# A change to a kernel

A Trainium2 kernel in raw Bass. Each change is traced through the code before it is run; then its result is given, and at the end why.

## The inputs

From the reference program:

~~~python
D_MODEL = 1024
BATCH = 1
SEQ = 256
DEPTH = 1
N_META = 16
S5_GROUP = 16
S5_GROUPS = 32
S5_WIDTH = S5_GROUP * S5_GROUPS
S5_STATE = 64
DT_MIN = 0.001
DT_MAX = 0.1
HG_HEADS = 4
HG_HEAD_DIM = 128
HG_WIDTH = HG_HEADS * HG_HEAD_DIM
CHUNK = 64
N_BRANCH = 2
IN_WIDTH = S5_WIDTH + 4 * HG_WIDTH + N_BRANCH * D_MODEL
IN_SPLITS = (S5_WIDTH, S5_WIDTH + HG_WIDTH, S5_WIDTH + 2 * HG_WIDTH,
             S5_WIDTH + 3 * HG_WIDTH, S5_WIDTH + 4 * HG_WIDTH)
N_EXPERTS = 32
TOP_K = 4
D_EXPERT = D_MODEL
SWIGLU_ALPHA = 1.702
SWIGLU_LIMIT = 7.0
MOE_BLOCK = 256
EPS = 1e-6
kernel_name = "hybrid_s5_hgrn2_moe_meta"
~~~

The reference program's inputs, by name, type and shape:

~~~text
x: float32 [1, 256, 1024]
meta_tokens: float32 [16, 1024]
norm1_gain: float32 [1, 1024]
w_in: float32 [1, 1024, 4608]
s5_lambda_re: float32 [1, 32, 64]
s5_lambda_im: float32 [1, 32, 64]
s5_log_dt: float32 [1, 32]
s5_b_re: float32 [1, 32, 64, 16]
s5_b_im: float32 [1, 32, 64, 16]
s5_c_re: float32 [1, 32, 16, 64]
s5_c_im: float32 [1, 32, 16, 64]
s5_d: float32 [1, 32, 16]
s5_w_glu: float32 [1, 512, 512]
hgrn_lb_logits: float32 [2, 512]
hgrn_norm_gain: float32 [1, 512]
w_branch_s5: float32 [1, 512, 1024]
w_branch_hgrn: float32 [1, 512, 1024]
w_out: float32 [1, 1024, 1024]
norm2_gain: float32 [1, 1024]
w_router: float32 [1, 1024, 32]
b_router: float32 [1, 32]
w_gate_up: float32 [1, 32, 1024, 2048]
b_gate_up: float32 [1, 32, 2048]
w_down: float32 [1, 32, 1024, 1024]
b_down: float32 [1, 32, 1024]
final_norm_gain: float32 [1024]
~~~

## The kernel

This version passes the check below. Parts that the changes do not touch are left out, as marked.

~~~python
from contextlib import ExitStack
import numpy as np
import concourse.bass as bass
from concourse import mybir
F32 = mybir.dt.float32
I32 = mybir.dt.int32
U32 = mybir.dt.uint32
ALU = mybir.AluOpType
ACT = mybir.ActivationFunctionType
AX = mybir.AxisListType.X
P = 128
META, SEQ = 16, 256
TOK = META + SEQ
D = 1024
KD = D // P
# ... lines 16 to 20 left out
TT = SEQ // P
E = 32
TOPK = 4
SLOTS = 64
EXTRA = 20
ITEMS = E + EXTRA
UP, DOWN = 4, 2
PIECES = UP + DOWN
# ... lines 29 to 35 stand in the diff
LEVELS = [64, 32, 16, 8, 4, 2, 1]
MAGIC = 1.5 * 2.0 ** 23
TWO_PI = 6.2831850
# ... lines 39 to 42 left out
C_IS = C_IE + E
C_GC = C_IS + SLOTS
# ... lines 45 to 48 left out
def shape_constants():
# ... lines 50 to 60 left out
    c[:, C_IS:C_IS + SLOTS] = np.arange(SLOTS)
# ... lines 62 to 68 left out
def build(nc, a, out):
    with ExitStack() as ctx:
        def sb(name, shape, dt=F32):
            return ctx.enter_context(nc.sbuf_tensor(name, shape, dt))
        def sem(name):
            return ctx.enter_context(nc.semaphore(name))
        ringf = sb("ring", [P, RING * PC])
        cst = sb("cst", [P, C_ALL])
# ... lines 77 to 85 stand in the diff
        zero_c = sb("zero_c", [P, 4])
        rout = sb("rout", [P, 1400])
        ix = sb("ix", [P, TT, 8], U32)
        idx = sb("idx", [1, ITEMS + 4], I32)
        def at(t, lo, *dims):
            n = int(np.prod(dims))
            v = t[:, lo:lo + n]
            if len(dims) == 1:
                return v
            names = "abcd"[:len(dims)]
            return v.rearrange("p (%s) -> p %s" % (" ".join(names), " ".join(names)),
                               **{k: d for k, d in zip(names, dims)})
        gatesf, w_mix = mixed[:, 0:2 * KD * SEQ], mixed[:, 2 * KD * SEQ:14336]
        gates = gatesf.rearrange("p (a b) -> p a b", a=2 * KD)
        BEYOND = 6144
        def home(place, n=1):
            if HOME[place] < RING:
                return ringf[:, HOME[place] * PC:(HOME[place] + n) * PC]
            lo = BEYOND + (HOME[place] - RING) * PC
            return mixed[:, lo:lo + n * PC]
# ... lines 106 to 109 left out
        iota_s = cst[:, C_IS:C_IS + SLOTS]
        L0 = 6 * PC
        xnT = at(ringf, L0, KD, TOK)
        uT = at(ringf, L0 + 2176, KW, TOK)
        v_m = ringf[0:META, L0 + 3264:L0 + 3264 + W5]
        L1 = 7 * PC
        v_a = at(ringf, L1, TT, W5)
        ogT = at(ringf, L1 + 1024, KW, SEQ)
        blk = at(ringf, L1 + 2048, 4, 4, P)
        win = [at(ringf, s * 4096, KD, 512) for s in range(2)]
        qT = at(ringf, 2 * PC, KW, SEQ)
        kT = at(ringf, 2 * PC + 1024, KW, TOK)
# ... lines 122 to 127 stand in the diff
        NT = TOK
        work = [at(ringf, B0 + i * NT, NT) for i in range(17)]
        turns, rnd, frac = work[0:2], work[2:4], work[4:6]
# ... lines 131 to 142 left out
        xsq = [at(ringf, H0 + 4096, D), at(ringf, H0 + 1536, D)]
        xs = [at(ringf, H0 + 4096, D), at(ringf, H0 + 5120, D)]
# ... lines 145 to 162 left out
        dec = [at(ringf, M0 + 4672, 1024), at(ringf, 2 * PC + 3072, 1024)]
        tmpl = at(rout, 512, 8, 64)
        khTm = rout[0:META, 0:W5]
# ... lines 166 to 195 stand in the diff
        lg, ex, mask = ([rout[:, 64 * j + 32 * t:64 * j + 32 * t + E] for t in range(TT)] for j in range(3))
        mx = [rout[:, 320 + 8 * t:328 + 8 * t] for t in range(TT)]
        nmx = [rout[:, 336 + t:337 + t] for t in range(TT)]
        den = [rout[:, 338 + t:339 + t] for t in range(TT)]
        ixf = [rout[:, 340 + 4 * t:344 + 4 * t] for t in range(TT)]
# ... lines 201 to 210 left out
        islot = at(rout, 1152, TT, ITEMS + 2)
        iwt = at(rout, 1264, TT, ITEMS + 2)
        slot, wt = ([table[:, t, 0:E] for t in range(TT)] for table in (islot, iwt))
        s = {}
        for n in """consts xload0 xload1 meta rows ident_in gain1_in gain1_turned gain1_ready s5rows bload cload glu_w branch5_w branchh_w out_w expert_rows
                    router_w router_b lastgain win0 win0_rest win1 out_stored
                    ones_set u_moved xs_ready turned_x xnT_ready turned_m
                    rows_turned s5rows_turned s5cols_ready s5r_exp s5r_ang s5r_sin s5r_v
                    bz_ready b_turned b_laid c_turned c_laid
                    proj proj_free bu bu_free ph rounded sines xs5 ysum
                    gelu_in gelu_sig g5_ready glu_mm glu_sig q_sig og_sig logf
# ... lines 222 to 228 stand in the diff
                    ct_mm ct_ready ysl_ready comb0 comb1 piece_used w_last xgs_ready xg_turned
                    grow_in down_bias
                    acol dch ach w_gate w_up ohb_ready h_turned hT_ready w_pickw var_in root_out""".split():
            s[n] = sem(n)
        landed = [sem(f"landed{i}") for i in range(PLACES)]
        x_d = a["x"].rearrange("b (t p) d -> p (b t) d", p=P)
        win_d = a["w_in"].rearrange("l (k p) n -> p (l k) n", p=P)
        gu_d = a["w_gate_up"].rearrange("l e (i p u j) n -> p (l e i) u (j n)", i=UP // 2, p=P, u=2)
        gu2_d = a["w_gate_up"].rearrange("l e (i p j) n -> p (l e i) (j n)", i=UP // 2, p=P)
        dn_d = a["w_down"].rearrange("l e (p i q) n -> p (l e) i (q n)", i=DOWN, p=P)
        dn2_d = a["w_down"].rearrange("l e (p q) n -> p (l e) (q n)", p=P)
        GROUPS = [0, 2, 1, 3, 4, 5, 6, 7, 8]
        NG = len(GROUPS)
        V_GROUP = 3
        SUM_PARTS = (NG, 0)
# ... lines 244 to 251 stand in the diff
            else:
# ... lines 253 to 259 stand in the diff
        LAST_ALONE = ALONE - UP - PIECES
# ... lines 261 to 267 stand in the diff
                return q * (16 * ROUND * PIECES // PLACES) + turns
# ... lines 269 to 275 stand in the diff
        @block.sync
        def _(sp):
            for t in range(TT):
                sp.dma_start(x[:, t, :], x_d[:, t, :]).then_inc(s["xload%d" % t], 16)
            for n in range(NG):
# ... lines 281 to 295 left out
                    sp.dma_start(w_glu, a["s5_w_glu"].rearrange("l (k p) n -> p (l k) n", p=P)).then_inc(s["glu_w"], 16)
                if n == 4:
                    sp.dma_start(w_b5, a["w_branch_s5"].rearrange("l (k p) n -> p (l k) n", p=P)).then_inc(s["branch5_w"], 16)
# ... lines 299 to 332 stand in the diff
            def load_more(q, lo, hi, last=False):
                e = None
                for r in range(lo, hi):
                    if e is None or r % PIECES == 0:
# ... lines 337 to 358 stand in the diff
            nc.gpsimd.memset(ones[:, :], 1.0).then_inc(s["ones_set"], 1)
            pr = lambda n, k: a[n].rearrange("l (k p) -> (l k) p", p=P)
            pool.dma_start(xm[:, :], a["meta_tokens"]).then_inc(s["meta"], 16)
            pool.dma_start(prow[0:8, :], pr("norm2_gain", 8)).then_inc(s["rows"], 16)
            pool.dma_start(prow[8:16, :], pr("hgrn_lb_logits", 8)).then_inc(s["rows"], 16)
            pool.dma_start(prow[16:20, :], pr("hgrn_norm_gain", 4)).then_inc(s["rows"], 16)
            pool.dma_start(grow[:, :], a["norm2_gain"].rearrange("l (i c) -> (l i) c", c=4 * P)).then_inc(s["grow_in"], 16)
            pool.dma_start(prow[20:24, :], a["s5_d"].rearrange("l (k g) h -> (l k) (g h)", k=4)).then_inc(s["rows"], 16)
# ... lines 367 to 373 left out
        def _(act):
            n_ach = [0]
            def link(ins):
                n_ach[0] += 1
                ins.then_inc(s["ach"], 1)
                act.wait_ge(s["ach"], n_ach[0])
            def f(o, i, fn, **k):
                return nc.scalar.activation(o, i, fn, **k)
            act.dma_start(small[0:ST, 0:2], a["s5_log_dt"].rearrange("l (i g) -> (l i) g", g=2)).then_inc(s["s5rows"], 16)
            act.dma_start(cst[:, 0:P], a["shape_consts"][:, 0:P]).then_inc(s["ident_in"], 16)
            act.dma_start(grow1[:, :], a["norm1_gain"].rearrange("l (k p) -> (l k) p", p=P)).then_inc(s["gain1_in"], 16)
# ... lines 385 to 389 left out
            def mean_root(v, n):
                return f(v, v, ACT.Sqrt, scale=1.0 / D, bias=zero_c[0:n, 2:3])
            nc.scalar.preload_act_table(ACT.Sqrt)
            act.wait_ge(s["var_in"], 1)
            mean_root(small[:, 4:5], P).then_inc(s["root_out"], 1)
            act.wait_ge(s["xload1"], 16)
            link(f(xsq[1], x[:, 1, :], ACT.Square, accum_out=small[:, 5:6]))
            mean_root(small[:, 5:6], P).then_inc(s["root_out"], 1)
            act.wait_ge(s["meta"], 16)
            link(f(xmn, xm[:, :], ACT.Square, accum_out=small[0:META, 8:9]))
            mean_root(small[0:META, 8:9], META).then_inc(s["root_out"], 1)
            act.wait_ge(s["s5rows"], 48)
            f(s5r[:, 2, :].rearrange("p (g n) -> p g n", g=2), small[0:ST, 0:2].unsqueeze(2).to_broadcast([ST, 2, 64]), ACT.Exp)\
# ... lines 403 to 405 left out
            for k in range(4, KD):
                last = f(xnT[:, k, META + P:META + 2 * P], ps[3][:, (k - 4) * P:(k - 3) * P], ACT.Identity, scale=gain1[:, k:k + 1])
# ... lines 408 to 411 left out
            f(s5w[:, 6, :], s5c[:, 1, :], ACT.Sin, scale=TWO_PI).then_inc(s["s5r_sin"], 1)
            f(s5w[:, 7, :], s5c[:, 1, :], ACT.Sin, scale=TWO_PI / 2).then_inc(s["s5r_sin"], 1)
            def turns_of(i):
                if i >= 2:
                    act.wait_ge(s["rounded"], i - 1)
                link(f(turns[i % 2], steps, ACT.Identity, scale=s5c[:, 1, i:i + 1]))
                f(rnd[i % 2], turns[i % 2], ACT.Identity, bias=zero_c[:, 3:4]).then_inc(s["ph"], 1)
            def sines_of(i):
# ... lines 420 to 426 left out
                f(cosT[i % 2], absf, ACT.Sin, scale=-TWO_PI, bias=zero_c[:, 1:2]).then_inc(s["sines"], 1)
            n_proj = [0]
            def proj_copy(dst, rows=P):
# ... lines 430 to 432 left out
                f(dst, ps[n % 2][0:rows, 0:dst.free_size()], ACT.Copy).then_inc(s["proj_free"], 1)
# ... lines 434 to 450 left out
            for c in range(2):
                for g in range(2):
                    last = f(cz[:, c, :, g * 64:(g + 1) * 64], cn[:, c], ACT.Identity,
                             scale=cst[:, C_GC + 2 * c + g:C_GC + 2 * c + g + 1])
            last.then_inc(s["c_ready"], 1)
            next_proj()
            for i in range(ST):
# ... lines 458 to 468 left out
                if i == 0:
                    act.wait_ge(s["c_turned"], 1)
                    for c in range(2):
                        last = f(blk[:, 2 + c, :, :], ps[6 + c][:, :].rearrange("p (a n) -> p a n", a=4), ACT.Copy)
# ... lines 473 to 475 left out
                if i == ST - 2:
                    act.wait_ge(s["acol"], 1)
                    link(f(small[:, 20:24], small[:, 16:20], ACT.Sigmoid, scale=-1.0))
                    f(small[:, 24:28], small[:, 20:24], ACT.Identity, scale=-1.0, bias=ones[:, 0:1])
                    link(f(kT, kT, ACT.Sigmoid))
                    for h in range(HEADS):
                        last = f(kT[:, h, :], kT[:, h, :], ACT.Identity, scale=small[:, 24 + h:25 + h], bias=small[:, 20 + h:21 + h])
# ... lines 483 to 486 left out
            f(kc.rearrange("p (a n) -> p a n", a=KW), kT[:, :, META:TOK], ACT.Identity, scale=-1.0, bias=ones[:, 0:1])
            act.wait_ge(s["logf"], 1)
            f(kT[:, :, 0:META], kT[:, :, 0:META], ACT.Identity, scale=-1.0, bias=ones[:, 0:1]).then_inc(s["kc_ready"], 1)
# ... lines 490 to 499 left out
            f(yt, yt, ACT.Sigmoid, scale=GELU_C).then_inc(s["gelu_sig"], 1)
# ... lines 501 to 522 left out
            for b in range(2):
                act.wait_ge(s["ms_mm"], b + 1)
                f(oms[:, 512 * b:512 * b + 512], ps[6 + b][:, :], ACT.Sqrt, scale=1.0 / P, bias=zero_c[:, 2:3])\
                    .then_inc(s["rms_out"], 1)
            def lay_sum(n, t, lo, hi, bank):
# ... lines 528 to 553 stand in the diff
            combine_parts(0)
            def one_item(w):
                act.wait_ge(s["gate_in"], w + 1)
                f(sgm, gt, ACT.Sigmoid, scale=1.702).then_inc(s["gate_sg"], 1)
                lay_gathered(w + 1, 2)
                combine_parts(w + 1)
                act.wait_ge(s["piece_used"], (w + 1) * PIECES)
                f(ysl, ps[2][:, :], ACT.Copy).then_inc(s["ysl_ready"], 1)
# ... lines 562 to 569 left out
            f(sgm, gt, ACT.Sigmoid, scale=1.702).then_inc(s["gate_sg"], 1)
            combine_parts(n_items)
            act.wait_ge(s["piece_used"], n_items * PIECES)
            f(ysl, ps[2][:, :], ACT.Copy).then_inc(s["ysl_ready"], 1)
            nc.scalar.preload_act_table(ACT.Sqrt)
            for t in range(TT):
                act.wait_ge(s[("comb0", "comb1")[t]], n_items + 1)
                link(f(squares, banks[3 - t][:, :], ACT.Square, accum_out=small[:, 40 + t:41 + t]))
                f(small[:, 40 + t:41 + t], small[:, 40 + t:41 + t], ACT.Sqrt, scale=1.0 / D, bias=zero_c[:, 2:3])\
                    .then_inc(s["root_out"], 1)
        @block.tensor
        def _(pe):
            def mm(o, l, r, start, stop):
                return nc.tensor.matmul(o, l, r, start=start, stop=stop, skip_group_check=True)
            def tr(o, i, n=P):
                return nc.tensor.transpose(o, i, ident[0:n, 0:n])
            def keep_warm(n, bank=2):
                for _ in range(n):
                    mm(ps[bank][:, 0:P], ones[:, :], ones[:, :], True, True)
# ... lines 589 to 592 left out
            tr(ps[6][:, 0:8], grow1[:, :], 8).then_inc(s["gain1_turned"], 1)
            for t in range(TT):
                pe.wait_ge(s["xs_ready"], t + 1)
                for k in range(KD):
                    last = tr(ps[2 * t + k // 4][:, (k % 4) * P:(k % 4 + 1) * P], xs[t][:, k * P:(k + 1) * P])
# ... lines 598 to 600 left out
            for k in range(KD):
                last = tr(ps[5][:, k * META:(k + 1) * META], xmn[:, k * P:(k + 1) * P], META)
# ... lines 603 to 605 left out
            for j in range(3):
                last = tr(ps[4][:, j * ST:(j + 1) * ST], s5r[:, j, :], ST)
# ... lines 608 to 610 left out
            def proj_tile(n, m):
                q = n_proj[0]
                n_proj[0] += 1
                if (n, m) == SUM_PARTS:
                    pe.wait_ge(s["proj_free"], PROJ.index((V_GROUP, 2)) + 1)
                    mm(ps[q % 2][0:META, :], cst[:, C_SEL:C_SEL + META], v_parts, True, True).then_inc(s["proj"], 1)
# ... lines 617 to 624 left out
                for k in range(KD):
# ... lines 626 to 628 left out
                    elif g == V_GROUP:
                        lo, hi = ((META, META + P), (META + P, TOK))[m]
                        last = mm(ps[q % 2][0:hi - lo, :], xnT[:, k, lo:hi], win[n % 2][:, k, :], k == 0, k == KD - 1)
                    else:
                        lo = 0 if g in (0, 2) else META
# ... lines 634 to 663 left out
            pe.wait_ge(s["rows"], 64)
# ... lines 665 to 719 left out
            def glu(b):
                for m in (2 * b, 2 * b + 1):
                    for k in range(KW):
                        last = mm(ps[6 + b][:, (m % 2) * SEQ:(m % 2 + 1) * SEQ], w_glu[:, k, m * P:(m + 1) * P], g5[:, k, :],
# ... lines 724 to 740 left out
            for h in range(HEADS):
                hs = slice(h * P, (h + 1) * P)
                mm(ps[6][:, hs], khTm[:, hs], v_m[:, hs], h == 0, h == 3)
            for h in range(HEADS):
                hs = slice(h * P, (h + 1) * P)
                last = mm(ps[7][:, hs], khT[:, h, :], v_a[:, 0, hs], h == 0, h == 3)
# ... lines 747 to 752 left out
            for h in range(HEADS):
                for c in range(TT):
                    j = 2 * h + c
                    o = ps[4 + j // 4][:, (j % 4) * P:(j % 4 + 1) * P]
                    mm(o, (st0, st1)[c][:, h, :], qe[:, j * P:(j + 1) * P], j % 4 == 0, False)
                    last = mm(o, v_a[:, c, h * P:(h + 1) * P], stot[:, j, :], False, j % 4 == 3)
            last.then_inc(s["o_mm"], 1)
            def branch(br, m):
                w, y = ((w_b5, y5), (w_bh, yh))[br]
                b, j = m // 2, m % 2
                for k in range(KW):
                    last = mm(ps[4 * br + b][:, j * SEQ:(j + 1) * SEQ], w[:, k, m * P:(m + 1) * P], y[:, k, :],
# ... lines 765 to 773 left out
            for b in range(2):
                mm(ps[6 + b][:, :], ones[:, :], o2[:, 512 * b:512 * b + 512], True, True).then_inc(s["ms_mm"], 1)
            for m in range(2, KD):
# ... lines 777 to 779 left out
            for m in range(KD):
                branch(1, m)
            def times_w_out(t, lo, hi, bank):
# ... lines 783 to 789 stand in the diff
                for k in range(lo, hi):
                    last = tr(ps[bank][:, (k - lo) * P:(k - lo + 1) * P], x[:, t, k * P:(k + 1) * P])
                last.then_inc(s["sum_turned"], 1)
            def logits(t, lo, hi, ready):
                pe.wait_ge(s["sumT_ready"], ready)
                for k in range(lo, hi):
                    last = mm(ps[(1, 5)[t]][:, 0:E], sumT[:, k, t * P:(t + 1) * P], wrt[:, k, :], k == 0, k == KD - 1)
                return last
            def add_bias(b):
                for h in range(2):
                    rows = slice(E * (2 * b + h), E * (2 * b + h + 1))
                    last = mm(ps[b][SLOTS * h:SLOTS * (h + 1), :], ohb[rows, :], bgu[rows, :], True, False)
# ... lines 802 to 811 stand in the diff
            times_w_out(1, 0, 512, 2)
            turn_sum(2, 0, 4, 8, 5)
            times_w_out(1, 512, 768, 3)
            pe.wait_ge(s["wrt_ready"], 1)
            logits(0, 0, 8, 2).then_inc(s["logit_mm"], 1)
# ... lines 817 to 821 left out
            logits(1, 2, 4, 3)
            pe.wait_ge(s["mask_ready"], 1)
            mm(ps[1][:, 64:64 + E], tri, mask[0], True, True).then_inc(s["rank_mm"], 1)
# ... lines 825 to 831 stand in the diff
            mm(ps[5][:, 64:64 + E], tri, mask[1], True, False)
            mm(ps[5][:, 64:64 + E], ones[:, :], mask[0], False, True).then_inc(s["rank_mm"], 1)
            for t in range(TT):
                last = mm(ps[3][0:E, 0:1], mask[t], ones[:, 0:1], t == 0, t == TT - 1)
            last.then_inc(s["rank_mm"], 1)
            pe.wait_ge(s["expert_rows"], 64)
# ... lines 838 to 844 stand in the diff
                pe.wait_ge(s["cnt_ready"], 1)
                pe.wait_ge(s["ysl_ready"], 2)
                mm(ps[2][0:E, 0:1], tri[0:E, 0:E], cx, True, True)
                mm(ps[2][0:1, 1:2], ones[0:E, 0:1], cx, True, True).then_inc(s["start_mm"], 1)
            def slots_in_rows():
                pe.wait_ge(s["slot_ready"], 1)
                pe.wait_ge(s["count_ready"], 1)
                for t in range(TT):
                    tr(ps[2][0:E, t * P:(t + 1) * P], slot[t])
                    last = tr(ps[2][0:E, (2 + t) * P:(3 + t) * P], wt[t])
                last.then_inc(s["tr_mm"], 1)
            def further_items():
# ... lines 857 to 859 left out
                for t in range(TT):
                    o = ps[2][:, P * t:P * (t + 1)]
                    mm(o[:, 0:EXTRA], slT[:, t * P:(t + 1) * P], further, True, False)
                    mm(o[:, 0:EXTRA], neg, ohc, False, True)
                    mm(o[:, 64:64 + EXTRA], wtT[:, t * P:(t + 1) * P], further, True, True)
                mm(ps[2][0:1, 2 * P:2 * P + EXTRA], cst[0:E, C_PI:C_PI + 1], further, True, True).then_inc(s["item_mm"], 1)
            def gather(w, bank):
# ... lines 867 to 879 stand in the diff
                for t in range(TT):
                    last = tr(ps[3][:, t * P:(t + 1) * P], pickw[:, t, :, :].rearrange("p a b -> p (a b)"))
                last.then_inc(s["ct_mm"], 1)
            def add_last(w, first=False):
                pe.wait_ge(s["ct_ready"], w + 1)
                pe.wait_ge(s["ysl_ready"], w + 1)
                for t, sm in ((0, "comb0"), (1, "comb1")):
                    for b in range(2):
# ... lines 888 to 894 stand in the diff
                w = m if q is None else pe.snap(q * ROUND + m)
                last_item = last_round and m == HEAD + ROUND - 1
# ... lines 897 to 906 stand in the diff
                    add_bias(0)
                    add_bias(1).then_inc(s["ohb_used"], 1)
                for i in range(UP):
                    piece = place(i).rearrange("p (j b c h x) -> p j b h c x", j=2, b=2, h=2, x=8)
                    for j in range(2):
                        for b in range(2):
                            for h in range(2):
                                last = mm(ps[b][SLOTS * h:SLOTS * (h + 1), :], xgT[:, i % 2, j, i // 2, :], piece[:, j, b, h, :, :],
                                          False, i == UP - 1 and j == 1)
                    last.then_inc(s["piece_used"], 1)
                    if q is None and i == 1 and m >= HEAD + ROUND - 4:
# ... lines 918 to 922 left out
                    if q is None and m == 2 and i == 0:
# ... lines 924 to 931 left out
                for c in range(4):
                    last = tr(ps[3][:, c * P:(c + 1) * P], up.rearrange("p (c q) -> p q c", q=4)[:, c, :])
                last.then_inc(s["h_turned"], 1)
                if not last_item:
                    turn_gathered(on(w + 1), 1)
                pe.wait_ge(s["hT_ready"], w + 1)
                for i in range(DOWN):
                    piece = place(UP + i)
                    for c in range(4):
                        for h in range(2):
                            last = mm(ps[2][SLOTS * h:SLOTS * (h + 1), :], hT[:, c, i, :],
                                      piece[:, c * D + 512 * h:c * D + 512 * h + 512], i == 0 and c == 0, i == DOWN - 1 and c == 3)
                    last.then_inc(s["piece_used"], 1)
                    if i == 0:
                        turn_last(on(w + 2))
            for m in range(HEAD + ROUND):
                item(m)
            pe.wait_ge(s["count_ready"], 1)
            n_rounds = pe.value_load(idx[0:1, ITEMS + 2:ITEMS + 3], min_val=(E - HEAD) // ROUND, max_val=(ITEMS - HEAD) // ROUND)
            last_round = pe.value_load(idx[0:1, ITEMS + 3:ITEMS + 4], min_val=(E - HEAD) // ROUND - 1, max_val=(ITEMS - HEAD) // ROUND - 1)
            with pe.Fori(1, last_round) as q:
                for m in range(HEAD, HEAD + ROUND):
                    item(m, q)
            for m in range(HEAD, HEAD + ROUND):
                item(m, last_round, True)
            add_last(n_rounds * ROUND + HEAD)
        @block.vector
        def _(dve):
            n_dch = [0]
            V = nc.vector
            def link(ins):
                n_dch[0] += 1
                ins.then_inc(s["dch"], 1)
                dve.wait_ge(s["dch"], n_dch[0])
            def tt(o, i0, i1, op):
                return V.tensor_tensor(out=o, in0=i0, in1=i1, op=op)
            def ts(o, i, s1, s2, op0, op1=None):
                return V.tensor_scalar(o, i, s1, s2, op0, op1) if op1 is not None else V.tensor_scalar(o, i, s1, None, op0)
            def stt(o, i0, sc, i1, op0, op1):
                return V.scalar_tensor_tensor(out=o, in0=i0, scalar=sc, in1=i1, op0=op0, op1=op1)
            def wide(col, n):
                return col.unsqueeze(2).to_broadcast([col.shape[0], col.shape[1], n])
            MU, AD, SU = ALU.mult, ALU.add, ALU.subtract
# ... lines 975 to 987 left out
            V.tensor_tensor_reduce(xsq[0], x[:, 0, :], x[:, 0, :], 1.0, 0.0, MU, AD, small[:, 4:5]).then_inc(s["var_in"], 1)
            scaled(1, small[:, 4:5], small[:, 6:7], xs[0], x[:, 0, :]).then_inc(s["xs_ready"], 1)
# ... lines 990 to 992 left out
            scaled(2, small[:, 5:6], small[:, 7:8], xs[1], x[:, 1, :]).then_inc(s["xs_ready"], 1)
            lay_turned(0, 0)
            scaled(3, small[0:META, 8:9], small[0:META, 9:10], xmn, xm).then_inc(s["xm_ready"], 1)
# ... lines 996 to 1015 left out
            ts(turn, turn, -0.5, None, ALU.max).then_inc(s["s5r_ang"], 1)
# ... lines 1017 to 1044 left out
            def fraction(i):
# ... lines 1046 to 1048 left out
                stt(frac[i % 2], rnd[i % 2], MAGIC, turns[i % 2], SU, SU).then_inc(s["rounded"], 1)
# ... lines 1050 to 1067 left out
            tt(small[:, 16:20], pcol[:, 20:24], pcol[:, 16:20], SU).then_inc(s["acol"], 1)
# ... lines 1069 to 1074 left out
            for i in range(ST):
# ... lines 1076 to 1107 left out
                tt(xim[i % 8], rot[1][:, z], rot[3][:, z], AD).then_inc(s["xs5"], 1)
# ... lines 1109 to 1176 left out
            for h in range(HEADS):
                last = stt(ogT[:, h, :], ogT[:, h, :], pcol[:, 24 + h:25 + h], osg[:, h, :], MU, MU)
# ... lines 1179 to 1207 left out
            for h in range(HEADS):
                last = stt(st1[:, h, :], st0[:, h, :], eb[:, h * SEQ + P - 1:h * SEQ + P], ps[7][:, h * P:(h + 1) * P], MU, AD)
# ... lines 1210 to 1215 left out
            def merge(br, b):
                dve.wait_ge(s["gate_sig"], 2 * br + 2)
                dve.wait_ge(s["br_mm"], 8 * br + 2 * b + 2)
                return tt((mrg[:, 2 * b:2 * b + 2, :], gates[:, KD + 2 * b:KD + 2 * b + 2, :])[br],
                          ps[4 * br + b][:, :].rearrange("p (a n) -> p a n", a=2),
                          gates[:, br * KD + 2 * b:br * KD + 2 * b + 2, :], MU)
# ... lines 1222 to 1231 left out
            for b in range(4):
                link(merge(1, b))
                tt(mrg[:, 2 * b:2 * b + 2, :], mrg[:, 2 * b:2 * b + 2, :], gates[:, KD + 2 * b:KD + 2 * b + 2, :], AD)\
                    .then_inc(s["mrg_ready"], 1)
# ... lines 1236 to 1241 stand in the diff
            V.tensor_copy(oh[:, 0:E], ident[0:E, 0:E])
            for g in range(1, 4):
                V.tensor_copy(oh_up[g - 1][:, 0:E], ident[E * g:E * (g + 1), E * g:E * (g + 1)])
# ... lines 1245 to 1247 left out
            def expert_of(w):
                return V.tensor_copy(ohb, oh_all[:, bass.ds(w, 1)].to_broadcast([P, SLOTS]))
            expert_of(0).then_inc(s["ohb_ready"], 1)
            def add_mixers(n, t, lo, hi, bank):
# ... lines 1252 to 1258 stand in the diff
                V.reciprocal(small[:, 34 + t:35 + t], small[:, 32 + t:33 + t]).then_inc(s["inv_ready"], 1)
            def chosen(t):
                dve.wait_ge(s["inv_ready"], t + 1)
                dve.wait_ge(s["logit_mm"], t + 1)
                link(stt(lg[t], ps[(1, 5)[t]][:, 0:E], small[:, 34 + t:35 + t], brt, MU, AD))
# ... lines 1264 to 1266 left out
                link(tt(hit, iota_e.unsqueeze(1).to_broadcast([P, TOPK, E]), ix[:, t, 0:TOPK].unsqueeze(2).to_broadcast([P, TOPK, E]), ALU.is_equal))
                V.tensor_reduce(mask[t], hit.rearrange("p k e -> p e k"), AX, AD).then_inc(s["mask_ready"], 1)
                ts(nmx[t], mx[t][:, 0:1], -1.0, None, MU).then_inc(s["logits_in"], 1)
# ... lines 1270 to 1278 stand in the diff
            dve.wait_ge(s["router_w"], 16)
            tt(wrt, wrt, wide(gain2, E), MU).then_inc(s["wrt_ready"], 1)
            dve.wait_ge(s["router_b"], 16)
            add_mixers(1, 0, 0, 512, 0)
            add_mixers(2, 0, 512, 1024, 1)
            dve.wait_ge(s["mixed"], 2)
# ... lines 1285 to 1290 left out
            dve.wait_ge(s["mixed"], 5)
            second_norm(1)
            dve.wait_ge(s["mask_ready"], 1)
# ... lines 1294 to 1298 left out
            dve.wait_ge(s["mask_ready"], 2)
# ... lines 1300 to 1303 left out
            ts(slot[0], slot[0], -4096.0, None, AD)
            dve.wait_ge(s["pick_ready"], 1)
            link(ts(slot[1], slot[1], -4096.0, None, AD))
            both = range(TT)
            dve.wait_ge(s["rank_mm"], 3)
            link(V.tensor_copy(cnt, ps[3][0:E, 0:1]))
            link(ts(cx, cnt, float(SLOTS), None, ALU.is_gt))
            for j in (2, 3):
                ins = stt(cx, cnt, float(SLOTS * j), cx, ALU.is_gt, AD)
# ... lines 1313 to 1315 left out
            dve.wait_ge(s["exped"], TT)
            link([tt(ex[t], ex[t], mask[t], MU) for t in both][-1])
            link([V.tensor_reduce(den[t], ex[t], AX, AD) for t in both][-1])
            link([V.reciprocal(den[t], den[t]) for t in both][-1])
            for t in both:
                last = ts(wt[t], ex[t], den[t], None, MU)
            last.then_inc(s["slot_ready"], 1)
            def take_gathered(w, bank):
                dve.wait_ge(s["xg_turned"], w + 1)
                tt(xgT.rearrange("p b j h n -> p (b j h) n"), ps[bank][:, :].rearrange("p (a n) -> p a n", a=KD),
                   wide(gain_x, SLOTS), MU).then_inc(s["xg_ready"], 1)
            take_gathered(0, 7)
            dve.wait_ge(s["slot_ready"], 1)
            for t in range(TT):
                last = V.tensor_copy(pickw[:, t, :, 0:E], wt[t].unsqueeze(1).to_broadcast([P, 2, E]))
            last.then_inc(s["w_pickw"], 1)
            def one_item(w, more=True):
                if more:
                    picks(w + 1).then_inc(s["pick_ready"], 1)
                dve.wait_ge(s["piece_used"], w * PIECES + UP)
                pair = [ps[b][:, :].rearrange("p (f g) -> p g f", g=2) for b in range(2)]
                for b in range(2):
                    last = ts(gt[:, 256 * b:256 * (b + 1)], pair[b][:, 0, :], LIMIT, None, ALU.min)
                last.then_inc(s["gate_in"], 1)
                for b in range(2):
                    last = ts(up[:, 256 * b:256 * (b + 1)], pair[b][:, 1, :], LIMIT, -LIMIT, ALU.min, ALU.max)
                last.then_inc(s["w_gate"], 1)
                dve.wait_ge(s["w_gate"], w + 1)
                stt(up, up, 1.0, gt, AD, MU).then_inc(s["w_up"], 1)
                dve.wait_ge(s["w_up"], w + 1)
                dve.wait_ge(s["gate_sg"], w + 1)
                tt(up, up, sgm, MU).then_inc(s["h_done"], 1)
                dve.wait_ge(s["h_turned"], w + 1)
                V.tensor_copy(hT, ps[3][:, :].rearrange("p (a b c) -> p a b c", a=4, b=2)).then_inc(s["hT_ready"], 1)
                dve.wait_ge(s["ct_mm"], w + 1)
                for t in range(TT):
                    for h in range(2):
                        last = ts(pickw[:, t, h, :], iota_s, islot[:, t, bass.ds(w, 1)], iwt[:, t, bass.ds(w, 1)],
                                  ALU.is_equal, MU)
# ... lines 1355 to 1363 left out
            link(ts(half[:, 0:1], ps[2][0:1, 1:2], 1.0 / ROUND, 0.4, MU, AD))
            link(ts(half[:, 0:1], half[:, 0:1], MAGIC, None, AD))
            link(ts(half[:, 0:1], half[:, 0:1], MAGIC, None, SU))
            ts(idx[0:1, ITEMS + 2:ITEMS + 3], half[:, 0:1], float((E - HEAD) // ROUND), None, AD)
            ts(idx[0:1, ITEMS + 3:ITEMS + 4], half[:, 0:1], float((E - HEAD) // ROUND - 1), None, AD)
            ts(idx[0:1, ITEMS + 1:ITEMS + 2], half[:, 0:1], float(ROUND), float(E - 1), MU, AD)
            ts(idx[0:1, ITEMS:ITEMS + 1], half[:, 0:1], float(ROUND), float(E), MU, AD).then_inc(s["count_ready"], 1)
            js, ja, jb = (j3[:, EXTRA * k:EXTRA * (k + 1)] for k in range(3))
            link(ts(js, iota_e[0:E, 0:EXTRA], first, None, SU))
            ts(ja, js, 0.0, None, ALU.is_ge)
            link(ts(jb, js, cx, None, ALU.is_lt))
# ... lines 1375 to 1377 left out
            link(ts(js, js, 1.0, None, AD))
# ... lines 1379 to 1385 left out
            for t in range(TT):
                V.tensor_copy(islot[:, t, E:ITEMS], ps[2][:, P * t:P * t + EXTRA])
# ... lines 1388 to 1395 left out
            dve.wait_ge(s["lastgain"], 16)
            for t in range(TT):
                dve.wait_ge(s["root_out"], 6 + t)
# ... lines 1399 to 1405 stand in the diff
        "b_down", "final_norm_gain"]
def kernel(**inputs):
    import concourse.bacc as bacc
# ... lines 1409 to 1416 left out
    out = nc.dram_tensor("out_0", (1, SEQ, D), F32, kind="ExternalOutput").ap()
# ... lines 1418 to 1420 left out
~~~

## The check

Each version is built for the chip and then run in the instruction-level simulator with its race detector on. The run must end, and the outputs must be finite and agree with the reference within bounds. A version can fail by a data race, a semaphore race, a deadlock, NaN or inf, wrong values, a read of memory that it has not written, or a refusal by the build. The simulator fills memory that was never written with NaN and refuses most reads of bytes that still belong to an earlier tile.

## Change 1, to the kernel above

~~~diff
--- before.py
+++ after.py
@@ -29,7 +29,8 @@
 PC = 4096
 PLACES = 10
 HEAD, ROUND = 2, 5
-HOME = [4, 5, 2, 3, 8, 9, 6, 7, 0, 1]
+HOME = [5, 2, 3, 8, 9, 6, 7, 0, 1, 4]
+PARKED = PLACES
 RING = 8
 EPS = 1e-6
 LIMIT = 7.0
@@ -77,9 +78,7 @@
         x = sb("x", [P, TT, D])
         mixed = sb("mixed", [P, 14336])
         ones = sb("ones", [P, P])
-        prow = sb("prow", [24, P])
-        grow1 = sb("grow1", [8, P])
-        grow = sb("grow", [2, 4 * P])
+        spare = sb("spare", [P, 1024])
         pcol = sb("pcol", [P, 40])
         s5c = sb("s5c", [P, 4, ST])
         small = sb("small", [P, 64])
@@ -122,6 +121,9 @@
         bT = at(ringf, 2 * PC + 2112, KW, TOK)
         xmn = ringf[0:META, 2 * PC:2 * PC + D]
         xm = ringf[0:META, 2 * PC + 1024:2 * PC + 1024 + D]
+        grow = ringf[0:2, 2 * PC + 3520:2 * PC + 3520 + 4 * P]
+        prow = ringf[0:24, L0 + 3776:L0 + 3776 + P]
+        grow1 = ringf[0:8, L0 + 3904:L0 + 3904 + P]
         s5r = at(ringf[0:ST], 2 * PC + 2112, 8, P)
         s5w = at(ringf, 2 * PC + 3136, 9, ST)
         B0 = 3 * PC
@@ -166,30 +168,32 @@
         o2 = at(w_mix, 0, 1024)
         yh = at(w_mix, 0, KW, SEQ)
         orn = at(w_mix, 1024, 1024)
-        w_out = at(ringf, 0, KD, D)
+        w_out = [at(ringf, PC * b, KD, 512) for b in range(2)]
         mrg = at(ringf, L0, KD, SEQ)
         w_glu = at(w_mix, 0, KW, W5)
         w_b5 = at(w_mix, 2048, KW, D)
         w_bh = at(w_mix, 6144, KW, D)
-        x2 = at(mixed, 0, TT, D)
+        parked = mixed[:, 0:PC]
         sumT = at(mixed, 2048, KD, SEQ)
         squares = at(mixed, 2048, D)
-        gt = at(mixed, 2048, 512)
-        sgm = at(mixed, 2560, 512)
-        up = at(mixed, 3072, 512)
-        hT = at(mixed, 3584, 4, 2, SLOTS)
+        up = at(spare, 0, 512)
+        sgm = at(spare, 512, 512)
+        iota_hi = mixed[:, 4864:4864 + SLOTS]
+        dummy = spare[:, :]
+        gt = at(mixed, 5632, 512)
+        hT = at(mixed, 5632, 4, 2, SLOTS)
         bgu = at(mixed, 4096, 512)
         xgT = at(mixed, 4608, 2, 2, 2, SLOTS)
         wrt = at(mixed, 4608, KD, E)
-        lgq = at(mixed, 4864, TT, P)
         xgS = at(mixed, 5120, 512)
-        brt = mixed[:, 5120:5120 + E]
-        ysl = at(mixed, 5632, 512)
+        brt = mixed[:, 5632:5632 + E]
+        ysl = at(mixed, 5120, 512)
         ctr = at(cst, C_MASK, SEQ)
         pick = at(cst, C_MASK + 256, TT, SLOTS)
         pickw = at(cst, C_MASK + 384, TT, 2, SLOTS)
         ohb = cst[:, C_MASK + 640:C_MASK + 640 + SLOTS]
         fgain = ringf[:, HOME[2] * PC:HOME[2] * PC + D]
+        result = at(ringf, HOME[2] * PC + 2048, TT, D)
         gain1, gain2, gain_x = pcol[:, 0:8], pcol[:, 8:16], pcol[:, 32:40]
         banks = [ctx.enter_context(nc.psum_tensor(f"ps{2 * i}", [P, 1024], F32)) for i in range(4)]
         ps = [banks[i // 2][:, 512 * (i % 2):512 * (i % 2) + 512] for i in range(8)]
@@ -222,7 +226,7 @@
                     kq_ready kc_ready og_gated c_ready decay_in decay_out level_in level_mm level_used diag_mm
                     eb_out kh_in kh_exp kh_ready kh_turned khT_ready st_mm st1_ready stot_ready
                     qe_ready o_mm o2_ready ms_mm yh_ready y5_ready gate_sig br_mm mrg_ready wo_mm
-                    x2_ready logit_mm logits_in exped mask_ready
+                    parked0 parked1 logit_mm logits_in exped mask_ready
                     rank_mm slot_ready tr_mm cnt_ready start_mm oh_ready item_mm idx_ready
                     rms_out pcol_in inv_m xm_ready ohb_used mixed sum_turned sumT_ready wrt_ready inv_ready count_ready og_used first_picks
                     pick_ready gathered xg_ready gate_in gate_sg h_done
@@ -244,8 +248,10 @@
         PROJ = [(n, m) for n in range(NG) for m in range(3 if GROUPS[n] == V_GROUP else 4)]
         PROJ.insert(PROJ.index((V_GROUP + 1, 1)), SUM_PARTS)
         LOOP_TILES = [(3, 1), (2, 1), (2, 1), (1, 2), (2, 1), (2, 1), (2, 1), (2, 0)]
+        def turn_of(r):
+            return r - (r > PARKED)
         def load_piece(q, e, r):
-            i, place = r % PIECES, r % PLACES
+            i, place = r % PIECES, turn_of(r) % PLACES
             if i < UP:
                 q.dma_start(home(place).rearrange("p (a n) -> p a n", a=1), gu_d[:, bass.ds(e * (UP // 2) + i // 2, 1), i % 2, :])\
                     .then_inc(landed[place], 16)
@@ -253,7 +259,7 @@
                 q.dma_start(home(place).rearrange("p (a n) -> p a n", a=1), dn_d[:, bass.ds(e, 1), i - UP, :])\
                     .then_inc(landed[place], 16)
         def load_pair(q, e, r):
-            i, place = r % PIECES, r % PLACES
+            i, place = r % PIECES, turn_of(r) % PLACES
             src = gu2_d[:, bass.ds(e * (UP // 2) + i // 2, 1), :] if i < UP else dn2_d[:, bass.ds(e, 1), :]
             q.dma_start(home(place, 2).rearrange("p (a n) -> p a n", a=1), src).then_inc(landed[place], 16)
         ALONE = PLACES + ROUND * PIECES
@@ -261,7 +267,7 @@
         def in_pair(r):
             return r % (ROUND * PIECES) // 2 != PLACES // 2
         def landing(r, q, last):
-            turns = 16 * (r // PLACES + 1)
+            turns = 16 * (turn_of(r) // PLACES + 1)
             if q is None:
                 return turns
             if r % 2 == 0:
@@ -269,7 +275,7 @@
             if in_pair(r) and not (last and r >= LAST_ALONE):
                 return None
             once_more = 16 * (ALONE // PLACES) + 16
-            if r % PLACES != 1:
+            if turn_of(r) % PLACES:
                 return once_more
             return q * 16 + once_more + (16 if last and r > LAST_ALONE + PLACES else 0)
         block = ctx.enter_context(nc.Block())
@@ -299,34 +305,46 @@
                 if n == 5:
                     sp.dma_start(w_bh, a["w_branch_hgrn"].rearrange("l (k p) n -> p (l k) n", p=P)).then_inc(s["branchh_w"], 16)
             sp.wait_ge(s["proj"], len(PROJ))
-            sp.dma_start(w_out, a["w_out"].rearrange("l (k p) n -> p (l k) n", p=P)).then_inc(s["out_w"], 16)
+            for b in range(2):
+                sp.dma_start(w_out[b], a["w_out"].rearrange("l (k p) n -> p (l k) n", p=P)[:, :, 512 * b:512 * b + 512])\
+                    .then_inc(s["out_w"], 16)
             sp.wait_ge(s["o_mm"], 1)
-            for r in (0, 1, 2):
-                load_piece(sp, 0, r)
+            for r in (0, 1, 9):
+                load_piece(sp, r // PIECES, r)
             sp.wait_ge(s["og_used"], 1)
-            load_piece(sp, 1, 7)
+            load_piece(sp, 1, 6)
             sp.wait_ge(s["yh_ready"], 2)
             sp.wait_ge(s["br_mm"], 8)
-            for r in (3, 4):
+            for r in (2, 3):
                 load_piece(sp, 0, r)
             sp.wait_ge(s["br_mm"], 16)
             sp.dma_start(wrt, a["w_router"].rearrange("l (k p) n -> p (l k) n", p=P)).then_inc(s["router_w"], 16)
             sp.dma_start(brt, a["b_router"].to_broadcast([P, E])).then_inc(s["router_b"], 16)
+            load_piece(sp, 0, 4)
+            def park(h):
+                sp.dma_start(parked[:, 2048 * h:2048 * h + 2048].rearrange("p (a n) -> p a n", a=1),
+                             dn_d[:, bass.ds(PARKED // PIECES, 1), PARKED % PIECES - UP, 2048 * h:2048 * h + 2048])\
+                    .then_inc(s["parked%d" % h], 16)
+            sp.wait_ge(s["mrg_ready"], 1)
+            park(0)
             for g in range(4):
                 b, h = g // 2, g % 2
                 sp.dma_start(bgu[E * g:E * (g + 1), :].rearrange("p (c x) -> p c x", x=8),
                              a["b_gate_up"].rearrange("l e (c h x) -> (l e) c h x", h=2, x=8)[:, 64 * b:64 * b + 64, h, :])\
                     .then_inc(s["expert_rows"], 16)
-            load_piece(sp, 0, 5)
             sp.wait_ge(s["ysl_ready"], 1)
             for h in range(2):
                 sp.dma_start(ysl[SLOTS * h:SLOTS * h + E, :],
                              a["b_down"].rearrange("l e n -> (l e) n")[:, 512 * h:512 * h + 512]).then_inc(s["down_bias"], 16)
+            sp.wait_ge(s["wo_mm"], 3)
+            load_piece(sp, 1, 7)
             sp.wait_ge(s["wo_mm"], 5)
-            for r in (6, 8, 9):
-                load_piece(sp, 1, r)
-            for r in range(PLACES, PLACES + ROUND * PIECES):
-                sp.wait_ge(s["piece_used"], r - PLACES + 1)
+            load_piece(sp, 1, 8)
+            load_piece(sp, 0, 5)
+            sp.wait_ge(s["logit_mm"], 2)
+            park(1)
+            for r in range(PARKED + 1, ALONE):
+                sp.wait_ge(s["piece_used"], r - PLACES + (r > PARKED + PLACES))
                 load_piece(sp, r // PIECES, r)
             sp.wait_ge(s["idx_ready"], 1)
             rounds = sp.value_load(idx[0:1, ITEMS + 2:ITEMS + 3], min_val=(E - HEAD) // ROUND, max_val=(ITEMS - HEAD) // ROUND)
@@ -337,22 +355,22 @@
                         e = sp.value_load(idx[0:1, bass.ds(q * ROUND + r // PIECES, 1)], min_val=0, max_val=E - 1)
                     if not in_pair(r) or (last and r >= LAST_ALONE):
                         sp.wait_ge(s["piece_used"], q * (ROUND * PIECES) + (r - PLACES + 1))
-                        load_piece(sp, e, r)
+                        load_piece(sp, e, ROUND * PIECES + r)
                     elif r % 2 == 0:
                         sp.wait_ge(s["piece_used"], q * (ROUND * PIECES) + (r - PLACES + 2))
-                        load_pair(sp, e, r)
+                        load_pair(sp, e, ROUND * PIECES + r)
             last_round = sp.value_load(idx[0:1, ITEMS + 3:ITEMS + 4], min_val=(E - HEAD) // ROUND - 1, max_val=(ITEMS - HEAD) // ROUND - 1)
             with sp.Fori(1, last_round) as q:
                 load_more(q, PLACES, ALONE)
             load_more(last_round, PLACES, ALONE, True)
             load_more(rounds, PLACES, HEAD * PIECES)
-            sp.wait_ge(s["piece_used"], rounds * (ROUND * PIECES) + (HEAD * PIECES - PLACES + 1))
+            sp.wait_ge(s["piece_used"], rounds * (ROUND * PIECES) + (HEAD * PIECES - PLACES + 2))
             sp.dma_start(fgain, a["final_norm_gain"].rearrange("(o n) -> o n", o=1).to_broadcast([P, D])).then_inc(s["lastgain"], 16)
             for t in range(TT):
                 for b in range(2):
                     hs = slice(512 * b, 512 * b + 512)
                     sp.wait_ge(s["w_last"], 2 * t + b + 1)
-                    sp.dma_start(out.rearrange("b (t p) d -> p (b t) d", p=P)[:, t, hs], x2[:, t, hs]).then_inc(s["out_stored"], 16)
+                    sp.dma_start(out.rearrange("b (t p) d -> p (b t) d", p=P)[:, t, hs], result[:, t, hs]).then_inc(s["out_stored"], 16)
             sp.wait_ge(s["out_stored"], 16 * 2 * TT)
         @block.gpsimd
         def _(pool):
@@ -528,26 +546,21 @@
                 act.wait_ge(s["sum_turned"], n)
                 f(sumT[:, lo:hi, t * P:(t + 1) * P], ps[bank][:, 0:(hi - lo) * P].rearrange("p (a n) -> p a n", a=hi - lo), ACT.Copy)\
                     .then_inc(s["sumT_ready"], 1)
-            def normed(t):
-                act.wait_ge(s["inv_ready"], t + 1)
-                f(x2[:, t, :], x[:, t, :], ACT.Identity, scale=small[:, 34 + t:35 + t]).then_inc(s["x2_ready"], 1)
             lay_sum(1, 0, 0, 4, 4)
             root(2, small[:, 32:33])
             lay_sum(2, 0, 4, 8, 5)
-            normed(0)
             lay_sum(3, 1, 0, 4, 6)
             lay_sum(4, 1, 4, 6, 7)
             lay_sum(5, 1, 6, 8, 4)
             root(3, small[:, 33:34])
-            normed(1)
             act.wait_ge(s["logits_in"], TT)
             for t in range(TT):
                 f(ex[t], lg[t], ACT.Exp, bias=nmx[t]).then_inc(s["exped"], 1)
             nc.scalar.preload_act_table(ACT.Sigmoid)
-            def lay_gathered(w, bank):
+            def lay_gathered(w, bank, dst=xgS):
                 act.wait_ge(s["gathered"], w + 1)
-                f(xgS, ps[bank][:, :], ACT.Copy).then_inc(s["xgs_ready"], 1)
-            lay_gathered(0, 6)
+                f(dst, ps[bank][:, :], ACT.Copy).then_inc(s["xgs_ready"], 1)
+            lay_gathered(0, 6, up)
             def combine_parts(w):
                 act.wait_ge(s["ct_mm"], w + 1)
                 f(ctr, ps[3][:, 0:SEQ], ACT.Copy).then_inc(s["ct_ready"], 1)
@@ -783,7 +796,7 @@
                 for k in range(KD):
                     if t == 0 and lo == 0 and k % 2 == 0:
                         pe.wait_ge(s["mrg_ready"], k // 2 + 1)
-                    last = mm(ps[bank][:, 0:hi - lo], mrg[:, k, t * P:(t + 1) * P], w_out[:, k, lo:hi], k == 0, k == KD - 1)
+                    last = mm(ps[bank][:, 0:hi - lo], mrg[:, k, t * P:(t + 1) * P], w_out[lo // 512][:, k, lo % 512:lo % 512 + hi - lo], k == 0, k == KD - 1)
                 last.then_inc(s["wo_mm"], 1)
             def turn_sum(n, t, lo, hi, bank):
                 pe.wait_ge(s["mixed"], n)
@@ -802,10 +815,10 @@
                 return last
             def gather_part(t):
                 for h in range(2):
-                    last = mm(ps[6][SLOTS * h:SLOTS * (h + 1), :], pick[:, t, :], x2[:, t, 512 * h:512 * h + 512],
+                    last = mm(ps[6][SLOTS * h:SLOTS * (h + 1), :], pick[:, t, :], x[:, t, 512 * h:512 * h + 512],
                               t == 0, t == TT - 1)
                 return last
-            pe.wait_ge(s["out_w"], 16)
+            pe.wait_ge(s["out_w"], 32)
             times_w_out(0, 0, 512, 0)
             times_w_out(0, 512, 1024, 1)
             turn_sum(1, 0, 0, 4, 4)
@@ -825,7 +838,6 @@
             logits(1, 4, 6, 4)
             logits(1, 6, 8, 5).then_inc(s["logit_mm"], 1)
             pe.wait_ge(s["first_picks"], 1)
-            pe.wait_ge(s["x2_ready"], 1)
             gather_part(0)
             keep_warm(4)
             pe.wait_ge(s["mask_ready"], 2)
@@ -838,7 +850,6 @@
             pe.wait_ge(s["ohb_ready"], 1)
             add_bias(0)
             pe.wait_ge(s["pick_ready"], 1)
-            pe.wait_ge(s["x2_ready"], 2)
             gather_part(1).then_inc(s["gathered"], 1)
             add_bias(1).then_inc(s["ohb_used"], 1)
             def first_of_further():
@@ -867,13 +878,13 @@
                 pe.wait_ge(s["pick_ready"], w + 1)
                 for t in range(TT):
                     for h in range(2):
-                        last = mm(ps[bank][SLOTS * h:SLOTS * (h + 1), :], pick[:, t, :], x2[:, t, 512 * h:512 * h + 512],
+                        last = mm(ps[bank][SLOTS * h:SLOTS * (h + 1), :], pick[:, t, :], x[:, t, 512 * h:512 * h + 512],
                                   t == 0, t == TT - 1)
                 last.then_inc(s["gathered"], 1)
-            def turn_gathered(w, bank):
+            def turn_gathered(w, bank, rows=xgS):
                 pe.wait_ge(s["xgs_ready"], w + 1)
                 for j in range(4):
-                    last = tr(ps[bank][:, j * P:(j + 1) * P], xgS.rearrange("p (c j) -> p j c", j=4)[:, j, :])
+                    last = tr(ps[bank][:, j * P:(j + 1) * P], rows.rearrange("p (c j) -> p j c", j=4)[:, j, :])
                 last.then_inc(s["xg_turned"], 1)
             def turn_last(w1):
                 pe.wait_ge(s["w_pickw"], w1)
@@ -888,7 +899,7 @@
                         hs = slice(SLOTS * b, SLOTS * (b + 1))
                         last = mm(ps[(6, 4)[t] + b][:, :], ctr[hs, t * P:(t + 1) * P], ysl[hs, :], first, True)
                     last.then_inc(s[sm], 1)
-            turn_gathered(0, 7)
+            turn_gathered(0, 7, up)
             def add_tokens(t, b):
                 mm(ps[(6, 4)[t] + b][:, :], ident, x[:, t, 512 * b:512 * b + 512], False, True)
             def item(m, q=None, last_round=False):
@@ -897,10 +908,14 @@
                 on = (lambda v: v) if q is None else pe.snap
                 def place(i):
                     r = m * PIECES + i
+                    if q is None and r == PARKED:
+                        pe.wait_ge(s["parked0"], 16)
+                        pe.wait_ge(s["parked1"], 16)
+                        return parked
                     count = landing(r, q, last_round)
                     if count is not None:
-                        pe.wait_ge(landed[r % PLACES], count)
-                    return home(r % PLACES)
+                        pe.wait_ge(landed[turn_of(r) % PLACES], count)
+                    return home(turn_of(r) % PLACES)
                 pe.wait_ge(s["xg_ready"], w + 1)
                 if m > 0:
                     pe.wait_ge(s["ohb_ready"], w + 1)
@@ -1236,6 +1251,7 @@
             V.memset(ysl, 0.0).then_inc(s["ysl_ready"], 1)
             V.memset(pickw, 0.0)
             V.memset(neg, -float(SLOTS))
+            ts(iota_hi, iota_s, 4096.0, None, AD)
             V.memset(oh[:, ITEMS:ITEMS + 2], 0.0)
             V.memset(islot[:, :, ITEMS:ITEMS + 2], 0.0)
             V.memset(iwt[:, :, ITEMS:ITEMS + 2], 0.0)
@@ -1252,7 +1268,7 @@
                 dve.wait_ge(s["wo_mm"], n)
                 tt(x[:, t, lo:hi], ps[bank][:, 0:hi - lo], x[:, t, lo:hi], AD).then_inc(s["mixed"], 1)
             def second_norm(t):
-                link(V.tensor_tensor_reduce(x2[:, t, :], x[:, t, :], x[:, t, :], 1.0, 0.0, MU, AD, small[:, 32 + t:33 + t]))
+                link(V.tensor_tensor_reduce(dummy, x[:, t, :], x[:, t, :], 1.0, 0.0, MU, AD, small[:, 32 + t:33 + t]))
                 ts(small[:, 32 + t:33 + t], small[:, 32 + t:33 + t], 1.0 / D, EPS, MU, AD).then_inc(s["var_in"], 1)
             def inverse(t):
                 dve.wait_ge(s["root_out"], 4 + t)
@@ -1270,9 +1286,9 @@
             def slots_of(t):
                 link(stt(slot[t], mask[t], 4096.0, ps[(1, 5)[t]][:, 64:64 + E], MU, AD))
             def first_pick(t):
-                return ts(pick[:, t, :], iota_s, 4096.0, slot[t][:, 0:1], AD, ALU.is_equal)
+                return ts(pick[:, t, :], iota_hi, slot[t][:, 0:1], small[:, 34 + t:35 + t], ALU.is_equal, MU)
             def pick_part(t, w):
-                return ts(pick[:, t, :], iota_s, islot[:, t, bass.ds(w, 1)], None, ALU.is_equal)
+                return ts(pick[:, t, :], iota_s, islot[:, t, bass.ds(w, 1)], small[:, 34 + t:35 + t], ALU.is_equal, MU)
             def picks(w):
                 pick_part(0, w)
                 return pick_part(1, w)
@@ -1399,7 +1415,7 @@
                 link(V.reciprocal(small[:, 42 + t:43 + t], small[:, 40 + t:41 + t]))
                 for b in range(2):
                     hs = slice(512 * b, 512 * b + 512)
-                    stt(x2[:, t, hs], ps[(6, 4)[t] + b], small[:, 42 + t:43 + t], fgain[:, hs], MU, MU).then_inc(s["w_last"], 1)
+                    stt(result[:, t, hs], ps[(6, 4)[t] + b], small[:, 42 + t:43 + t], fgain[:, hs], MU, MU).then_inc(s["w_last"], 1)
 _INS = ["x", "meta_tokens", "norm1_gain", "w_in", "s5_lambda_re", "s5_lambda_im", "s5_log_dt", "s5_b_re",
         "s5_b_im", "s5_c_re", "s5_c_im", "s5_d", "s5_w_glu", "hgrn_lb_logits", "hgrn_norm_gain", "w_branch_s5",
         "w_branch_hgrn", "w_out", "norm2_gain", "w_router", "b_router", "w_gate_up", "b_gate_up", "w_down",
~~~

### Trace

1. The diff in order.
- `HOME` rotated; `PARKED = 10`.
- `prow`, `grow1` and `grow` move into the ring; `spare` [P,1024] is new.
- `w_out` becomes two slot-sized halves.
- `x2` goes; `parked` is mixed 0:4096. `up`, `sgm` and `dummy` use `spare`; `gt` and `hT` share mixed 5632; `xgS` and `ysl` share 5120; `brt` moves to 5632; `iota_hi` is at 4864; `result` is behind `fgain`.
- `x2_ready` goes; `parked0` and `parked1` arrive.
- `turn_of` enters `load_piece`, `load_pair`, `landing` and `place`; preload order and `piece_used` waits change.
- ACT loses `normed`; `lay_gathered(0)` targets `up`.
- PE gathers from `x`; DVE puts the inverse root into `pick`; output goes through `result`.

2. Are all first pieces loaded, at the right places? Loads are 0,1,9,6,2,3,4,7,8,5, with 10 parked. Slots: 0→5, 1→2, 9→4 after `o_mm`, the slots released there before. 6→7 follows `og_used`, as slot 7 did. 2→3 and 3→8 follow `br_mm` 8. 4→9 is mixed 10240:14336, formerly `w_bh`, and follows `br_mm` 16. 7→0 follows `wo_mm` 3: the third product is `(1,0,512)`, the last reader of `w_out[0]`. 8→1 and 5→6 follow `wo_mm` 5, after all readers of `w_out[1]` and `mrg`. Expert arguments 0 or 1 match r//6. All ten are accounted for.

3. Are static overwrites guarded? r=11: turn 10, old piece 0, waits 1. r=20: turn 19, old piece 9, waits 10. r=21: turn 20, old piece 11, waits 21-10+1=12. r=39: turn 38, old piece 29, waits 30. Every wait equals old piece plus one.

4. Pairs need adjacent slots. In `load_more`, r=12 becomes 42, turn 41, place 1: slots 2,3. Places 3, 5 and 7 give 8,9, 6,7 and 0,1. r=20 becomes 50, turn 49, place 9: slot 4 and next 5, and piece 51 has turn 50, place 0, slot 5. Its predecessors are 40 and 41; the wait is 30+20-10+2=42. The lone r=10 becomes 40, predecessor 30, wait 31.

5. Do `landed` counts agree? Static turns 0..38 give places 0..8 four loads and place 9 three. Piece 40 makes place 9 64; `landing(40)` gives 64. Piece 41 makes place 0 80, expected 80. For q=1: r=12 gives 48+32=80, the fifth load of place 1; r=20 gives 80, the fifth of place 9; r=30 gives 96, the sixth; r=40 gives 112, the seventh; r=41 gives 16+80=96, the sixth of place 0. In the last round, r=31 gives 16q+80 after 4+q earlier loads; r=33 at place 2 gives 80, the fifth; r=39 at place 8 gives 80; r=41 gives 16q+96, the next at place 0. Pair increments fall only on odd places, so even places stay clean. No count is off.

6. Could parking overwrite live data? `park(0)` writes gates rows 0..7, read by `merge(0,b)`; `mrg_ready` 1 comes after `merge(1,0)`, whose gate writes lie in rows 8 and up. The `merge(0,b)` calls are in lines left out, but `mrg_ready` comes after a sum with their result. `park(1)` writes 2048:4096, where `sumT` was, after `logit_mm` 2, the last `logits` call. `dn_d` index is expert 1, half 0, which is piece 10. PE waits for both halves on separate semaphores. The Trainium skill's DMA page says one semaphore per transfer in flight is safe, and the full count means landed.

7. `out_w` now receives 2×16 on one semaphore; the only wait is for the full 32, so no partial count can satisfy it.

8. `xgS` and `ysl` share bytes: can ACT write `xgS` while PE still needs `ysl`? In item w, ACT writes `xgS` after `gathered` w+2, counted by `gather(w+1, 2)`. That gather fills `ps[2]`, whose last reader from item 3 on is the `ysl` copy, and its first line waits only for `pick_ready`; the `ysl_ready` wait printed for it is in `add_last`. So `add_last(w)` should precede it, though the calling lines 924 to 931 are left out. The skill's TensorE page states that matmuls complete in program order, so `gathered` then covers those reads. The other direction: ACT writes `ysl` after `piece_used` (w+1)*6, past `turn_gathered(w+1)`. Item 0 stages through `up`, so the loaded bias survives the first gather.

9. `gt` against `hT`: `hT` is written after `h_turned`; ACT's read of `gt` was awaited through `gate_sg` and the DVE read through `w_up`. The next `gt` waits for `piece_used` (w+1)*6+4, past the down products reading `hT`. Closed.

10. `up` as first staging: `dummy` writes by `second_norm` precede the `pick_ready` that `gather_part(1)` needs; ACT then writes, PE transposes, and DVE writes `up` only after `piece_used` 4. That chain is ordered.

11. `iota_hi` at 4864:4928 lies in old `yh`. The DVE write follows `merge(1,3)`, which waited for `br_mm` 16, so PE has finished. `wrt` ends at 4864. `xgT` covers it later, by `take_gathered(0,7)` on the same DVE after both picks. `brt` at 5632:5664 stays clear of the `ysl` memset and bias DMA, and `gt` is written only after the logits.

12. Values: a pick row is now one-hot times `small[:,34+t]`, and the gather of `x` gives x times inverse root, as `x2` did; `gain_x` still multiplies. `chosen` waits `inv_ready` before the picks. `slot` still holds +4096 at `first_pick`. Two fp32 pointer scalars share a dtype, as the skill's DVE operand page requires. With `x2_ready` gone, `first_picks` and `pick_ready` come after DVE's `mixed` writes of `x`. The sum in `x` remains intact for `add_tokens`.

13. `fgain` in slot 3, place 2: the last piece there is 30R+3, and the wait is 30R+4. `result` is columns 2048:4096 of that slot, written after `lastgain`, hence later.

14. Moved rows: `prow` begins at L0+3776, exactly where `v_m` ends, `grow1` at 3904, ending 4032. `grow` is 3520:4032 of slot 2, past `s5w` (3280) and `bT` (3200). `dec[1]` overlaps it, but is a later stage; its exact guard and some aliases (`H0`, `M0`) are left out.

15. Space: 32768+14336+2048+128+1024+40+64+64+4+1400+16+56 columns is 51948, or 207792 bytes, with ST=16. Against about 208 KiB, about 5,000 bytes remain for `cst`, about 1,250 columns. `C_ALL` is left out; visible parts are 128+32+64+4+16+1 plus at least 704 from `C_MASK`, and `tri` if held there. It appears to fit; growth is 1 KiB.

16. The forecast is a pass. The riskiest new access is `xgS` over `ysl`, closed by `gathered`, with `add_last` ahead of the gather into bank 2, and by `piece_used` the other way. Remaining doubt sits in the hidden ring aliases and the tight space.

Verdict before the run: it passes the check (chance of passing: 76 in 100).

### Result

The version passed the check. It also gave the right result on a Trainium2 chip.

## Why change 1 passed

A near version failed with a data race:

~~~text
RaceCondition: Single-core race (core 0)
WRITE(ring) without proper synchronization with prior op READ(ring) which is PE instruction #1067, but this WRITE is only synchronized with PE instructions through #1066. The current op is SDMA packets on HWDGE queue of SP (qSPDynamicHW) engines 0,1,2,3,4,5,6,7,8,9,10,11,12,13,14,15 (#71 on engine 0).
Prior Instruction I-2515 :  PE Matmult wait:S[landed0]>=64 out=[dt.float32@ps0_set:[[1024, 64], [1, 512]]] in=[dt.float32@ring_set+20480:[[32768, 128], [16, 64], [1, 8]], dt.float32@mixed_set+4864:[[14336, 128], [1, 64]]] start_tensor_calc=False stop_tensor_calc=False tile_size=(128, 64) tile_position=(0, 0) 
[cut]
~~~

From that version to this one:

~~~diff
--- before.py
+++ after.py
@@ -186,5 +186,4 @@
         xgT = at(mixed, 4608, 2, 2, 2, SLOTS)
         wrt = at(mixed, 4608, KD, E)
-        lgq = at(mixed, 4864, TT, P)
         xgS = at(mixed, 5120, 512)
         brt = mixed[:, 5632:5632 + E]
@@ -357,8 +356,8 @@
                     if not in_pair(r) or (last and r >= LAST_ALONE):
                         sp.wait_ge(s["piece_used"], q * (ROUND * PIECES) + (r - PLACES + 1))
-                        load_piece(sp, e, r)
+                        load_piece(sp, e, ROUND * PIECES + r)
                     elif r % 2 == 0:
                         sp.wait_ge(s["piece_used"], q * (ROUND * PIECES) + (r - PLACES + 2))
-                        load_pair(sp, e, r)
+                        load_pair(sp, e, ROUND * PIECES + r)
             last_round = sp.value_load(idx[0:1, ITEMS + 3:ITEMS + 4], min_val=(E - HEAD) // ROUND - 1, max_val=(ITEMS - HEAD) // ROUND - 1)
             with sp.Fori(1, last_round) as q:
~~~

The easiest place to break was the reload that jumps over the parked piece. `turn_of(r)` is `r - (r > PARKED)`, so among the indices of `load_more` the shift is missing at r = 10 only.

`load_more` restarts at `PLACES`, 10, each round, but for q = 1 that is really piece 40. The line that keeps it right is `load_piece(sp, e, ROUND * PIECES + r)`. Piece 40 has turn 39, place 9, slot 4; its predecessor there is piece 30, and `piece_used` 31 covers it. The expert half is unchanged, since 30 is a multiple of 6.

The near version passed plain `r`. Turn 10 gave place 0, slot 5, ring column 20480, still held by piece 31. PE waits for piece 31 with `landed0` at 64 (turn 30), which is the wait and address in the message. `piece_used` 31 covers reads through piece 30 only, so the write was ordered before none of its waits reached piece 31: the message's instruction #1067 is the first of that piece's eight products. The message names the read; that the unnamed write is this r = 10 load is derived from the code.

From r = 11 on, adding 30 leaves the place unchanged, so pair and lone loads there already agreed. The rule, that a slot's overwrite must wait for its last reader, comes from the message; the slots come from the code.

The trace in hindsight. The forecast was right. Step 4 decided it: "The lone r=10 becomes 40, predecessor 30, wait 31"; steps 3 and 5 recount correctly. Step 16 instead called `xgS` over `ysl` the riskiest access, though the near run broke on the ring reload.

Step 6 is false where it says "`mrg_ready` comes after a sum with their result": of the `merge(0,b)` results, the sum before `mrg_ready` 1 reads only `mrg` rows 0 and 1, the result of `merge(0,0)`. The other three `merge(0,b)` calls are in lines left out.

Steps 8 and 12 rest partly on left-out calls, step 14 on hidden aliases, and step 15 on the unseen `C_ALL`. The result settles that the build fits and that the simulator found no race there; the chip run shows right values.

To carry over. When a ring's piece-to-slot map skips one piece, evaluate it at the first index of every restarted loop and match the slot's real previous piece with the wait, because at an index not past the skipped piece a map that is no longer periodic needs the rebased piece number.
